# A change to a kernel

A Trainium2 kernel in Tile for eight cores. Each change is traced through the code before it is run; then its result is given, and at the end why.

## The inputs

From the reference program:

~~~python
D_MODEL = 1024
BATCH = 1
SEQ = 1024
DEPTH = 1
CHUNK = 64
N_LEFT_CHUNKS = 8
BAND = (N_LEFT_CHUNKS + 1) * CHUNK
REL_CLIP = 256
D_MIX = D_MODEL
HEAD_DIM = 64
D_RWKV = D_MIX // 2
D_ATTN = D_MIX - D_RWKV
H_RWKV = D_RWKV // HEAD_DIM
H_ATTN = D_ATTN // HEAD_DIM
DECAY_LORA = 64
AAA_LORA = 64
GATE_LORA = 128
D_FF = ((8 * D_MODEL // 3 + 127) // 128) * 128
N_RWKV_COLS = 3 * D_RWKV + DECAY_LORA + AAA_LORA + GATE_LORA
N_IN_COLS = N_RWKV_COLS + 3 * D_ATTN
N_MOD = 9
NORM_EPS = 1e-6
QK_EPS = 1e-6
LNX_EPS = 64e-5
kernel_name = "hybrid_rwkv7_chunkattn_macaron_adaln"
_first_inputs = setup_float32
~~~

The reference program's inputs, by name, type and shape, before any split over the cores:

~~~text
x: bfloat16 [1, 1024, 1024]
c: bfloat16 [1, 1024]
w_ada: bfloat16 [1, 1024, 9216]
b_ada: bfloat16 [1, 9216]
norm1_g: bfloat16 [1, 1024]
ffn1_w1: bfloat16 [1, 1024, 2816]
ffn1_w3: bfloat16 [1, 1024, 2816]
ffn1_w2: bfloat16 [1, 2816, 1024]
norm2_g: bfloat16 [1, 1024]
w_in: bfloat16 [1, 1024, 3328]
mu_shift: bfloat16 [1, 1792]
w0: bfloat16 [1, 512]
w_decay_up: bfloat16 [1, 64, 512]
a0: bfloat16 [1, 512]
w_a_up: bfloat16 [1, 64, 512]
w_g_up: bfloat16 [1, 128, 512]
k_k: bfloat16 [1, 512]
k_a: bfloat16 [1, 512]
r_k: bfloat16 [1, 8, 64]
lnx_g: bfloat16 [1, 512]
lnx_b: bfloat16 [1, 512]
q_norm_g: bfloat16 [1, 64]
k_norm_g: bfloat16 [1, 64]
rel_bias: bfloat16 [1, 8, 513]
w_out: bfloat16 [1, 1024, 1024]
norm3_g: bfloat16 [1, 1024]
ffn2_w1: bfloat16 [1, 1024, 2816]
ffn2_w3: bfloat16 [1, 1024, 2816]
ffn2_w2: bfloat16 [1, 2816, 1024]
~~~

## The kernel

This version passes the check below.

~~~python
import contextlib
from concourse import mybir, bass
from concourse.masks import make_identity
from concourse.kernels.custom_comms import mesh
BF = mybir.dt.bfloat16
F32 = mybir.dt.float32
H = mybir.dt.float16
I32 = mybir.dt.int32
U8 = mybir.dt.uint8
A = mybir.AluOpType
ACT = mybir.ActivationFunctionType
AX = mybir.AxisListType
ALL = ("core_a", "core_b", "hbm")
G8 = [list(range(8))]
DEC = 0.30326532985631671
def input_shard_spec():
    h1 = (None, ALL)
    return {
        "ffn1_w1": (None, None, ALL), "ffn1_w3": (None, None, ALL), "ffn1_w2": (None, ALL, None),
        "ffn2_w1": (None, None, ALL), "ffn2_w3": (None, None, ALL), "ffn2_w2": (None, ALL, None),
        "w0": h1, "a0": h1, "k_k": h1, "k_a": h1, "lnx_g": h1, "lnx_b": h1,
        "w_decay_up": (None, None, ALL), "w_a_up": (None, None, ALL), "w_g_up": (None, None, ALL),
        "r_k": (None, ALL, None), "rel_bias": (None, ALL, None),
    }
def kernel(tc, ins, outs):
    nc = tc.nc
    V, S, P, T = nc.vector, nc.scalar, nc.gpsimd, nc.tensor
    out = outs[0]
    with tc.sbuf_pool(name="const", bufs=1) as cp, tc.sbuf_pool(name="work", bufs=2) as wp, \
            tc.sbuf_pool(name="one", bufs=1) as op, \
            tc.tile_pool(name="mm", bufs=2, space=bass.MemoryType.PSUM) as pmm, \
            tc.tile_pool(name="mx", bufs=4, space=bass.MemoryType.PSUM) as pmx, \
            tc.tile_pool(name="sc", bufs=1, space=bass.MemoryType.PSUM) as psc:
        _body(tc, nc, V, S, P, T, ins, out, cp, wp, op, pmm, pmx, psc)
class _Drive:
    def __init__(self, streams):
        self.T, self.done = 0.0, {}
        self.live = [[g(self.done), 0.0, None, p] for p, g in enumerate(streams)]
    def run(self, until=None):
        T, done, live = self.T, self.done, self.live
        while live and until not in done:
            T = self.step(T, done, live)
        self.T = T
    def step(self, T, done, live):
        ok = [x for x in live if x[2] is None or x[2] in done]
        for x in ok:
            if x[2] is not None:
                x[1] = max(x[1], done[x[2]])
                x[2] = None
        assert ok
        rdy = [x for x in ok if x[1] <= T + 1e-9]
        if not rdy:
            T = min(x[1] for x in ok)
            return T
        x = min(rdy, key=lambda y: y[3])
        done["now"] = x[1]
        try:
            r = next(x[0])
        except StopIteration:
            live.remove(x)
            return T
        if isinstance(r, str):
            x[2] = r
        elif isinstance(r, int):
            x[3] = r
        else:
            T += r[0]
            x[1] = T + r[1]
        for k in [k for k in done if done[k] is None]:
            done[k] = x[1]
        return T
def _body(tc, nc, V, S, P, T, ins, out, cp, wp, op, pmm, pmx, psc):
    first = contextlib.ExitStack()
    first.enter_context(tc.manual_schedule())
    sync = nc.sync
    pid = nc.sync.partition_id()
    def ct(shape, dt, name):
        return cp.tile(shape, dt, name=name)
    vec = ct([128, 128], BF, "vec")
    vecc = ct([8, 128], BF, "vecc")
    S.dma_start(out=vecc[:], in_=ins["c"][0].rearrange("(b p) -> b p", p=128))
    wbig = ct([128, 9216], BF, "wbig")
    wada1 = wbig[:, 0:2048].rearrange("p (b c) -> p b c", b=8)
    wada2 = wbig[:, 2048:9216].rearrange("p (b c) -> p b c", b=8)
    wout = wbig[:, 0:8192].rearrange("p (b c) -> p b c", b=8)
    sync.dma_start(out=wada1, in_=ins["w_ada"][0].rearrange("(b p) c -> p b c", p=128)[:, :, bass.ds(pid * 256, 256)])
    S.dma_start(out=vec[0:8, :], in_=ins["norm1_g"][0].rearrange("(b p) -> b p", p=128))
    S.dma_start(out=vec[8:16, :], in_=ins["norm2_g"][0].rearrange("(b p) -> b p", p=128))
    S.dma_start(out=vec[16:24, :], in_=ins["norm3_g"][0].rearrange("(b p) -> b p", p=128))
    S.dma_start(out=vec[24:96, :], in_=ins["b_ada"][0].rearrange("(b p) -> b p", p=128))
    S.dma_start(out=vec[96:98, :], in_=ins["mu_shift"][0, 1536:1792].rearrange("(b p) -> b p", p=128))
    bufX = [ct([128, 4096], BF, f"bufX{h}") for h in range(2)]
    bufN = [ct([128, 4096], BF, f"bufN{h}") for h in range(2)]
    xt = [b[:].rearrange("p (b d) -> p b d", b=4) for b in bufX]
    for b in range(4):
        sync.dma_start(out=xt[0][:, b, :], in_=ins["x"][0, b * 128:(b + 1) * 128, :])
    w1s, w3s, w2s = [], [], []
    for i in (1, 2):
        w1s.append(w1s[0] if w1s else ct([128, 8, 352], BF, "w1"))
        w3s.append(w3s[0] if w3s else ct([128, 8, 352], BF, "w3"))
        w2s.append(w2s[0] if w2s else ct([128, 3, 1024], BF, "w2"))
    def load_w13(i, eng=sync):
        w1, w3 = w1s[i], w3s[i]
        eng.dma_start(out=w1[:], in_=ins[f"ffn{i+1}_w1"][0].rearrange("(b p) c -> p b c", p=128))
        eng.dma_start(out=w3[:], in_=ins[f"ffn{i+1}_w3"][0].rearrange("(b p) c -> p b c", p=128))
    def load_w2(i, eng=sync):
        w2 = w2s[i]
        eng.dma_start(out=w2[:, 0:2, :], in_=ins[f"ffn{i+1}_w2"][0, 0:256].rearrange("(b p) c -> p b c", p=128))
        eng.dma_start(out=w2[0:96, 2, :], in_=ins[f"ffn{i+1}_w2"][0, 256:352])
    n1T = [None, None]
    def rsqrt(x, n, p=128, tag="", width=16):
        t = wp.tile([128, width], I32, name="rs_t" + tag)
        y = wp.tile([128, width], F32, name="rs_y" + tag)
        a = wp.tile([128, width], F32, name="rs_a" + tag)
        V.tensor_single_scalar(t[0:p, 0:n], x.bitcast(I32), 1, A.logical_shift_right)
        V.tensor_scalar(y[0:p, 0:n].bitcast(I32), t[0:p, 0:n], -1.0, float(0x5F3759DF), A.mult, A.add)
        for _ in range(2):
            V.tensor_tensor(a[0:p, 0:n], y[0:p, 0:n], y[0:p, 0:n], A.mult)
            V.scalar_tensor_tensor(a[0:p, 0:n], a[0:p, 0:n], -0.5, x, A.mult, A.mult)
            V.scalar_tensor_tensor(y[0:p, 0:n], a[0:p, 0:n], 1.5, y[0:p, 0:n], A.add, A.mult)
        return y
    ident = ct([128, 128], BF, "ident")
    make_identity(nc, ident[:])
    identh = ct([128, 128], H, "identh")
    V.tensor_copy(identh[:], ident[:])
    onesb = ct([128, 128], BF, "onesb")
    P.memset(onesb[:], 1.0)
    selff = ct([128, 2], F32, "selff")
    P.memset(selff[:], 0.0)
    P.memset(selff[0:64, 0:1], 1.0)
    P.memset(selff[64:128, 1:2], 1.0)
    vT = ct([128, 106], F32, "vT")
    pv = pmx.tile([128, 8], BF, name="px")
    T.transpose(pv[:], vecc[:], ident[0:8, 0:8])
    V.tensor_copy(vT[:, 0:8], pv[:])
    thc = ct([128, 8], F32, "thc")
    S.activation(thc[:], vT[:, 0:8], ACT.Tanh, scale=0.5)
    cs = ct([128, 8], BF, "cs")
    V.scalar_tensor_tensor(cs[:], thc[:], 1.0, vT[:, 0:8], A.add, A.mult)
    omu = ct([128, 2], F32, "omu")
    def vec_rest():
        pv2 = pmx.tile([128, 128], BF, name="px")
        T.transpose(pv2[:, 0:98], vec[0:98, :], ident[0:98, 0:98])
        V.tensor_copy(vT[:, 8:106], pv2[:, 0:98])
        V.tensor_scalar(omu[:], vT[:, 104:106], -1.0, 1.0, A.mult, A.add)
    mod = ct([128, 72], F32, "mod")
    mods = {}
    gs1 = ct([128, 8], F32, "gs1")
    sh1 = mod[:, 0:8]
    def ada(wt, nb, j0):
        ps = pmx.tile([128, 512], F32, name="px")
        for j in range(nb):
            for kb in range(8):
                T.matmul(ps[:, j:j + 1], wt[:, kb, j * 128:(j + 1) * 128], cs[:, kb:kb + 1], start=kb == 0, stop=kb == 7)
            if (j + 1) % 2 == 0:
                yield 1.3, 0
        mine = ct([128, nb], F32, f"mod_m{j0}")
        V.tensor_copy(mine[:], ps[:, 0:nb])
        mods[j0] = mine
        yield 0, 0
        ev = ct([128, 8, nb], F32, f"mod_e{j0}")
        mesh.tile_mesh_allgather_device(tc, ev[:], mine[:], "R p f -> S p R f", replica_groups=G8)
        V.scalar_tensor_tensor(mod[:, j0:j0 + 8 * nb], ev[:].rearrange("p r f -> p (r f)"), 0.5, vT[:, 32 + j0:32 + j0 + 8 * nb], A.mult, A.add)
    def gains(i, col):
        g = gs1 if i == 1 else ct([128, 8], F32, f"gs{i}")
        V.scalar_tensor_tensor(g[:], mod[:, col:col + 8], 1.0, vT[:, 8 * i:8 * i + 8], A.add, A.mult)
        return g
    def norm1(h):
        nT = bufN[h][:].bitcast(H).rearrange("p (k t) -> p k t", k=8)
        n1T[h] = nT
        ssq = ct([128, 4], F32, f"ssq{h}")
        xh = xt[h].bitcast(H)
        junk, junk2 = bufN[h][:, 0:1024], bufN[h][:, 1024:2048]
        for b in range(4):
            if b % 2 == 0:
                S.activation(junk, xt[h][:, b, :], ACT.Square, scale=1.0 / 32, accum_out=ssq[:, b:b + 1])
            else:
                V.tensor_tensor_reduce(junk2, xt[h][:, b, :], xt[h][:, b, :], 1.0 / 1024, 0.0, A.mult, A.add, ssq[:, b:b + 1])
            if h:
                yield 0, 0.6
        if h == 0:
            yield "modc"
        xe = ct([128, 4], F32, f"xe{h}")
        V.tensor_scalar(xe[:], ssq[:], 1e-6, None, A.add)
        rs = rsqrt(xe[:], 4)
        if h:
            yield 0, 1.5
        for b in range(4):
            if b % 2 or h == 0:
                V.tensor_scalar(xh[:, b, :], xt[h][:, b, :], rs[:, b:b + 1], None, A.mult)
            else:
                S.activation(xh[:, b, :], xt[h][:, b, :], ACT.Copy, scale=rs[:, b:b + 1])
            if h:
                yield 0, 0.5
        if h == 0:
            yield "mod1"
        for kp in range(4):
            ps = pmx.tile([128, 2, 512], H, name="px")
            for k in range(2):
                for b in range(4):
                    T.transpose(ps[:, k, b * 128:(b + 1) * 128], xh[:, b, (2 * kp + k) * 128:(2 * kp + k + 1) * 128], identh[:])
            for k in range(2):
                kb = 2 * kp + k
                if k == 0:
                    S.activation(nT[:, kb, :], ps[:, k, :], ACT.Identity, scale=gs1[:, kb:kb + 1], bias=sh1[:, kb:kb + 1])
                else:
                    V.tensor_scalar(nT[:, kb, :], ps[:, k, :], gs1[:, kb:kb + 1], sh1[:, kb:kb + 1], A.mult, A.add)
            yield 0.6, (0.6 if h and kp < 3 else 0.0)
    pk = [ct([128, 4, 384], H, f"pk{h}") for h in range(2)]
    lblast = ct([128, 2], H, "lblast")
    KT = ct([128, 8, 128], H, "KT")
    xo = pk[1][:].rearrange("p a b -> p (a b)")[:, 0:1024].bitcast(BF)
    extz = KT[0:1].rearrange("p a b -> p (a b)")[:, 0:512].bitcast(BF)
    win = ct([128, 8, 6, 64], BF, "win")
    wlo = ct([128, 8, 256], BF, "wlo")
    m1 = ct([128, 128], F32, "m1")
    m2 = ct([128, 128], F32, "m2")
    shi = ct([128, 128], BF, "shi")
    e127 = ct([128, 128], BF, "e127")
    mGf = bufN[1][:, 1024:1536].rearrange("p (q t) -> p q t", q=4)
    mG = ct([128, 4, 128], U8, "mG")
    kk_b = ct([128, 64], BF, "kk_b")
    ka_b = ct([128, 64], BF, "ka_b")
    rk_b = ct([128, 64], BF, "rk_b")
    gng_b = ct([128, 64], BF, "gng_b")
    gnb_b = ct([128, 64], BF, "gnb_b")
    gcb = ct([128, 2], BF, "gcb")
    gcol = ct([128, 2], F32, "gcol")
    mu_b = ct([128, 3, 64], BF, "mu_b")
    lup = ct([128, 128], BF, "lup")
    V.memset(lup[:], 0.0)
    lbias = ct([128, 128], BF, "lbias")
    V.memset(lbias[:], 0.0)
    wg = ct([128, 64], BF, "wg")
    extc = ct([1, 1], F32, "extc")
    hank = ct([128, 640], BF, "hank")
    bias = ct([128, 640], BF, "bias")
    def bulk_loads():
        load_w13(0)
        sync.dma_start(out=xt[1], in_=ins["x"][0, 512:1024, :].rearrange("(b p) d -> p b d", p=128))
        sync.dma_start(out=wada2, in_=ins["w_ada"][0].rearrange("(b p) c -> p b c", p=128)[:, :, bass.ds(2048 + pid * 896, 896)])
        load_w2(0)
        sync.dma_start(out=xo[0:64, :], in_=ins["x"][0, bass.ds(pid * 64, 64), :])
        sync.dma_start(out=xo[64:128, :], in_=ins["x"][0, bass.ds(512 + pid * 64, 64), :])
        sync.dma_start(out=wlo[:], in_=ins["w_in"][0].rearrange("(b p) c -> p b c", p=128)[:, :, 1536:1792])
        sync.dma_start(out=kk_b[:], in_=ins["k_k"][0].partition_broadcast(128))
        sync.dma_start(out=ka_b[:], in_=ins["k_a"][0].partition_broadcast(128))
        sync.dma_start(out=rk_b[:], in_=ins["r_k"][0, 0].partition_broadcast(128))
        sync.dma_start(out=gng_b[:], in_=ins["lnx_g"][0].partition_broadcast(128))
        sync.dma_start(out=gnb_b[:], in_=ins["lnx_b"][0].partition_broadcast(128))
        sync.dma_start(out=gcb[0:64, 0:1], in_=ins["q_norm_g"][0].rearrange("(p o) -> p o", o=1))
        sync.dma_start(out=gcb[0:64, 1:2], in_=ins["k_norm_g"][0].rearrange("(p o) -> p o", o=1))
        for j in range(3):
            sync.dma_start(out=mu_b[:, j, :], in_=ins["mu_shift"][0, bass.ds(j * 512 + pid * 64, 64)].partition_broadcast(128))
        sync.dma_start(out=lup[0:64, 0:64], in_=ins["w_decay_up"][0])
        sync.dma_start(out=lup[64:128, 64:128], in_=ins["w_a_up"][0])
        sync.dma_start(out=lbias[0:1, 0:64], in_=ins["w0"][:, :])
        sync.dma_start(out=lbias[0:1, 64:128], in_=ins["a0"][:, :])
        sync.dma_start(out=wg[:], in_=ins["w_g_up"][0])
        sync.dma_start(out=ext[0:1, 0:513], in_=ins["rel_bias"][0])
        for j in range(6):
            off = (0, 512, 1024, 1792, 2304, 2816)[j]
            sync.dma_start(out=win[:, :, j, :], in_=ins["w_in"][0].rearrange("(b p) c -> p b c", p=128)[:, :, bass.ds(off + pid * 64, 64)])
    def load_wout():
        sync.dma_start(out=wout[0:64, :, :], in_=ins["w_out"][0, 0:512].rearrange("(r p) d -> p r d", p=64))
        sync.dma_start(out=wout[64:128, :, :], in_=ins["w_out"][0, 512:1024].rearrange("(r p) d -> p r d", p=64))
    def pool_consts():
        def tri(dst, base, cm, step, cmp, fill):
            P.affine_select(out=dst, in_=dst, pattern=[[step, 128]], compare_op=cmp, fill=fill, base=base, channel_multiplier=cm)
        for m, strict in ((m1, 0), (m2, 1)):
            P.memset(m[0:64, :], 0.0)
            P.memset(m[64:128, :], -DEC)
            P.affine_select(out=m[0:64, :], in_=m[0:64, :], pattern=[[1, 128]], compare_op=A.is_ge, fill=DEC, base=-strict, channel_multiplier=-1)
            P.affine_select(out=m[64:128, :], in_=m[64:128, :], pattern=[[1, 128]], compare_op=A.is_ge, fill=0.0, base=-64 - strict, channel_multiplier=-1)
        P.memset(shi[:], 0.0)
        tri(shi[:], 0, 1, -1, A.not_equal, -1.0)
        tri(shi[:], 1, 1, -1, A.not_equal, 1.0)
        P.memset(e127[:], 0.0)
        P.affine_select(out=e127[:, 0:1], in_=e127[:, 0:1], pattern=[[0, 1]], compare_op=A.not_equal, fill=1.0, base=-127, channel_multiplier=1)
        P.memset(mGf, 1.0)
        for q in range(4):
            P.affine_select(out=mGf[:, q, :], in_=mGf[:, q, :], pattern=[[1, 128]], compare_op=A.is_ge, fill=0.0, base=-(1 - q % 2), channel_multiplier=-1)
        V.tensor_copy(mG[:], mGf)
    def zero_persist(h):
        d = persist[h]
        P.memset(d["Gsb"][:], 0.0)
        P.memset(d["LX"][:, :, 0:128], 0.0)
        P.memset(d["QP"][:, :, 64:128], 0.0)
        P.memset(d["KP"][:, :, 64:128], 0.0)
        P.memset(d["TM"][:, 1024:1088], 0.0)
        P.memset(d["St"][:], 0.0)
        P.memset(d["AT"][:, 4, :], 0.0)
    def param_prep():
        px = pmx.tile([128, 8, 128], BF, name="px")
        for kb in range(8):
            T.transpose(px[:, kb, :], xo[:, kb * 128:(kb + 1) * 128], ident[:])
        V.tensor_copy(xoT[:], px[:])
        V.memset(gcol[64:128, :], 1.0)
        V.tensor_scalar(gcol[0:64, 0:1], gcb[0:64, 0:1], 8.0, None, A.mult)
        V.tensor_copy(gcol[0:64, 1:2], gcb[0:64, 1:2])
        V.tensor_copy(extc[:], ext[0:1, 512:513])
        V.memset(extz, 0.0)
        V.tensor_scalar(ext[0:1, 513:1024], extz[0:1, 0:511], extc[0:1, 0:1], None, A.add)
        extd = nc.dram_tensor("extd", [1024], BF)
        sync.dma_start(out=extd[:].unsqueeze(0), in_=ext)
        sync.dma_start(out=hank[:], in_=bass.AP(extd, 129, [[1, 128], [1, 640]]))
    FB = ((0, 128), (128, 128), (256, 96))
    def ffn(i, h, rhs_of, gq, res):
        w1, w3, w2 = w1s[i], w3s[i], w2s[i]
        yield -2 + h if i == 0 else 10 + h
        hT = wp.tile([128, 3, 512], BF, name="hT")
        for f, (f0, fn) in enumerate(FB):
            if i == 0 and h == 0 and f == 1:
                lateb["done"]["s1"] = None
            if i == 0 and h == 0 and f == 2:
                yield from ada2()
            p1 = pmm.tile([128, 512], F32, name="mm")
            for kb in range(8):
                T.matmul(p1[0:fn, :], w1[:, kb, f0:f0 + fn], rhs_of(kb), start=kb == 0, stop=kb == 7)
                if kb == 3:
                    yield 1.0, 0
            th = wp.tile([128, 512], F32, name="th")
            S.activation(th[0:fn, :], p1[0:fn, :], ACT.Tanh, scale=0.5)
            yield 1.0, 0
            p3 = pmm.tile([128, 512], F32, name="mm")
            for kb in range(8):
                T.matmul(p3[0:fn, :], w3[:, kb, f0:f0 + fn], rhs_of(kb), start=kb == 0, stop=kb == 7)
                if kb == 3:
                    yield 1.0, 0
            u = wp.tile([128, 512], F32, name="u")
            V.scalar_tensor_tensor(u[0:fn, :], th[0:fn, :], 1.0, p1[0:fn, :], A.add, A.mult)
            V.tensor_tensor(hT[0:fn, f, :], u[0:fn, :], p3[0:fn, :], A.mult)
            yield 1.0, (1.5 if f == 2 else 0)
            if i == 0 and h == 0 and f == 2:
                ada2_end()
                param_prep()
                zero_persist(1)
        pbuf, rbuf = bufX[h], bufN[h]
        pbt, rbt = (pbuf[:].bitcast(H), rbuf[:].bitcast(H)) if i == 0 else (pbuf[:], rbuf[:])
        gq = lateb[gq]
        nq = 2 if (i, h) == (1, 1) else 1
        nd = 8 // nq
        sl = lambda q: slice(q * 4096 // nq, (q + 1) * 4096 // nq)
        recv = []
        for q in range(nq):
            part = pbt[:, sl(q)].rearrange("p (s d t) -> p s d t", s=8, d=nd)
            for dl in range(nd):
                db = q * nd + dl
                po = pmm.tile([128, 512], F32, name="mm")
                for f, (f0, fn) in enumerate(FB):
                    T.matmul(po[:], w2[0:fn, f, db * 128:(db + 1) * 128], hT[0:fn, f, :], start=f == 0, stop=f == 2)
                pov = po[:].rearrange("p (s t) -> p s t", s=8)
                if db % 2 == 0:
                    S.activation(part[:, :, dl, :], pov, ACT.Copy, scale=gq[:, db:db + 1])
                else:
                    V.tensor_scalar(part[:, :, dl, :], pov, gq[:, db:db + 1], None, A.mult)
                yield 0.75, 0
            if q == nq - 1:
                if i == 0 and h == 1:
                    lateb["done"]["phase2"] = None
                yield -10 + h
            rq = rbt[:, sl(q)].rearrange("p (s f) -> p s f", s=8)
            mesh.tile_mesh_alltoall_device(tc, rq, part.rearrange("p s d t -> p s (d t)"), replica_groups=G8)
            recv.append(rq)
        yield 0, 5.0
        for rq in recv:
            ps = pmx.tile([128, 512], F32, name="px")
            for r in range(8):
                T.matmul(ps[:, 0:64 * nd], ident[:], rq[:, r, :], start=r == 0, stop=r == 7)
            res["ps"] = ps
            yield 1.7, 0
    def bc8(v):
        return v.unsqueeze(2).to_broadcast([128, 8, 64])
    def norm_own(hT, gs, sh, dst):
        sq = wp.tile([128, 8, 64], BF, name="no_sq")
        S.activation(sq[:], hT[:], ACT.Square, scale=1.0 / 32)
        t1 = wp.tile([128, 8, 64], F32, name="no_t1")
        P.tensor_tensor(t1[:], hT[:], bc8(gs), A.mult)
        yield 0, 0.8
        ps = pmx.tile([128, 512], F32, name="px")
        for b in range(8):
            T.matmul(ps[:, 0:64], onesb[:], sq[:, b, :], start=b == 0, stop=b == 7)
        xe = wp.tile([128, 64], F32, name="no_xe")
        V.tensor_scalar(xe[:], ps[:, 0:64], 1e-6, None, A.add)
        yield 0.5, 0.5
        rs = rsqrt(xe[:], 64, tag="o", width=64)
        yield 0, 2.2
        V.tensor_tensor(t1[:], t1[:], rs[:].unsqueeze(1).to_broadcast([128, 8, 64]), A.mult)
        V.tensor_tensor(dst, t1[:], bc8(sh), A.add)
        yield 0, 1.5
    xoT = ct([128, 8, 128], BF, "xoT")
    Send = ct([64, 64], F32, "Send")
    h1T = [ct([128, 8, 64], F32, f"h1T{h}") for h in range(2)]
    h2T = h1T
    persist = []
    for h in range(2):
        d = dict(
            Gsb=ct([128, 4, 512], BF, f"Gsb_{h}"), LX=ct([128, 4, 256], BF, f"LX0_{h}"),
            QP=ct([128, 4, 128], H, f"QP_{h}"), KP=ct([128, 4, 128], H, f"KP_{h}"),
            TM=ct([128, 1088], BF, f"TM_{h}"), St=ct([128, 4, 64], BF, f"St_{h}"), AT=ct([128, 5, 64], BF, f"AT_{h}"),
        )
        persist.append(d)
    ext = persist[1]["Gsb"][0:1].rearrange("p a b -> p (a b)")[:, 0:1024]
    def mixer(h, n2, loa, st, done):
        d = persist[h]
        Gsb, LX, QP, KP, St, AT = (d[k] for k in ("Gsb", "LX", "QP", "KP", "St", "AT"))
        yield 2 if h else -3
        pkh = pk[h]
        st["ycat"] = wp.tile([128, 4, 128], BF, name="ycat")
        rkt = op.tile([128, 4, 128], H, name="rkt")
        TM = d["TM"][:, 0:1024].rearrange("p (q c k) -> p q c k", q=4, c=4)
        TMf = d["TM"]
        vv = wp.tile([128, 4, 64], H, name="vv")
        stk = lambda q, c: TMf[:, (4 * q + c) * 64:(4 * q + c) * 64 + 128]
        dmu = op.tile([128, 4, 192], H, name="dmu")
        sqs = op.tile([128, 3, 4, 64], BF, name="sqs")
        ssq = op.tile([128, 12], F32, name="ssqm")
        ssq3 = ssq[:].rearrange("p (j b) -> p j b", j=3)
        lmx = op.tile([128, 2, 512], H, name="lmx")
        sg = wp.tile([128, 512], H, name="sg")
        thz = op.tile([128, 4, 128], F32, name="thz")
        lw1 = op.tile([128, 4, 64], F32, name="lw1")
        av = op.tile([128, 4, 64], H, name="av")
        Ee = op.tile([128, 4, 64], BF, name="Ee")
        Em = op.tile([128, 4, 64], BF, name="Em")
        Ep = op.tile([128, 4, 64], BF, name="Ep")
        e01 = wp.tile([64, 8], F32, name="e01")
        def w_in(tb):
            ps = pmx.tile([128, 512], F32, name="px")
            for kb in range(8):
                T.matmul(ps[:, 0:384], n2[:, tb * 128:(tb + 1) * 128, kb], win[:, kb, :, :].rearrange("p j c -> p (j c)"), start=kb == 0, stop=kb == 7)
            S.copy(pkh[:, tb, :], ps[:, 0:384])
        def lora_in():
            lm4 = lmx[:].rearrange("p j (r t) -> p j r t", r=8)
            lo5 = loa[:].rearrange("p r (j a t) -> p j a r t", j=2, a=2)
            V.tensor_tensor(lm4[:, 0, :, 1:64], lo5[:, 0, 0, :, 1:64], lo5[:, 0, 1, :, 0:63], A.add)
            V.tensor_tensor(lm4[:, :, 1:8, 0], lo5[:, :, 0, 1:8, 0], lo5[:, :, 1, 0:7, 63], A.add)
            if h:
                V.tensor_tensor(lm4[:, :, 0, 0], lo5[:, :, 0, 0, 0], lblast[:], A.add)
            else:
                V.tensor_copy(lm4[:, :, 0, 0], lo5[:, :, 0, 0, 0])
                V.tensor_copy(lblast[:], lo5[:, :, 1, 7, 63])
            S.activation(lmx[0:64, 0, :], lmx[0:64, 0, :], ACT.Tanh)
            V.tensor_tensor(lm4[:, 1, :, 1:64], lo5[:, 1, 0, :, 1:64], lo5[:, 1, 1, :, 0:63], A.add)
        def lora_up():
            pz = pmx.tile([128, 4, 128], F32, name="px")
            for tb in range(4):
                T.matmul(pz[:, tb, :], lmx[:, 0, tb * 128:(tb + 1) * 128], lup[:], start=True, stop=False)
                T.matmul(pz[:, tb, :], onesb[:], lbias[:], start=False, stop=True)
            S.activation(thz[:], pz[:], ACT.Tanh, scale=0.5)
            V.tensor_scalar(lw1[:], thz[:, :, 0:64], 1.0, None, A.add)
            V.tensor_scalar(av[:], thz[:, :, 64:128], 0.5, 0.5, A.mult, A.add)
        def decay():
            pD = pmx.tile([128, 2, 4, 64], F32, name="px")
            T.matmul(pD[:, 0], m1[:], lw1[:], start=True, stop=True)
            T.matmul(pD[:, 1], m2[:], lw1[:], start=True, stop=True)
            S.activation(Ep[:], pD[:, 1], ACT.Exp)
            S.activation(Ee[:], pD[:, 0], ACT.Exp)
            S.activation(Em[:], pD[:, 0], ACT.Exp, scale=-1.0)
            pH = pmx.tile([128, 512], F32, name="px")
            for c in range(4):
                T.matmul(pH[0:64, 2 * c:2 * c + 2], lw1[:, c, :], selff[:], start=True, stop=True)
            S.activation(e01[:], pH[0:64, 0:8], ACT.Exp, scale=-DEC)
        def shift(pr):
            ps = pmx.tile([128, 512], F32, name="px")
            psv = ps[:, 0:384].rearrange("p (a c) -> p a c", a=2)
            for a in range(2):
                tb = 2 * pr + a
                prev = pkh[:, tb - 1, 0:192] if tb else (pk[0][:, 3, 0:192] if h else None)
                T.matmul(psv[:, a, :], shi[:], pkh[:, tb, 0:192], start=True, stop=prev is None)
                if prev is not None:
                    T.matmul(psv[:, a, :], e127[:], prev, start=False, stop=True)
            V.tensor_tensor(dmu[:, 2 * pr:2 * pr + 2, :], psv, mu_b[:].rearrange("p j c -> p (j c)").unsqueeze(1).to_broadcast([128, 2, 192]), A.mult)
        def qk_sq(pr):
            b = slice(2 * pr, 2 * pr + 2)
            qk = pkh[:, b, 192:320].rearrange("p b (j c) -> p j b c", j=2)
            P.tensor_tensor(sqs[:, 1:3, b], qk, qk, A.mult)
            V.tensor_reduce(ssq3[:, 1:3, b], sqs[:, 1:3, b], AX.X, A.add)
        w_in(0)
        lora_in()
        yield 1.4, 0
        w_in(1)
        yield 1.4, 0
        lora_up()
        S.activation(sg[:], lmx[:, 1, :], ACT.Tanh, scale=0.5)
        V.tensor_scalar(sg[:], sg[:], 0.5, 0.5, A.mult, A.add)
        w_in(2)
        if h:
            yield 2.0, 0
            yield "pre0"
        shift(0)
        qk_sq(0)
        yield (0.4 if h else 2.4), 0
        decay()
        yield 1.8, 0
        w_in(3)
        yield 1.4, 0.5
        shift(1)
        qk_sq(1)
        V.tensor_tensor(rkt[:], dmu[:, :, 0:128], pkh[:, :, 0:128], A.add)
        V.tensor_tensor(vv[:], dmu[:, :, 128:192], pkh[:, :, 128:192], A.add)
        yield 0.5, 0.8
        rr, kr = rkt[:, :, 0:64], rkt[:, :, 64:128]
        kkr = op.tile([128, 4, 64], H, name="kkr")
        V.tensor_tensor(kkr[:], kr, kk_b[:].unsqueeze(1).to_broadcast([128, 4, 64]), A.mult)
        V.tensor_tensor(sqs[:, 0], kkr[:], kkr[:], A.mult)
        V.tensor_reduce(ssq[:, 0:4], sqs[:, 0], AX.X, A.add)
        xe = op.tile([128, 12], F32, name="xem")
        V.tensor_scalar(xe[:, 0:4], ssq[:, 0:4], 1e-24, None, A.max)
        V.tensor_scalar(xe[:, 4:12], ssq[:, 4:12], 64e-6, None, A.add)
        rn = rsqrt(xe[:], 12, tag="m")
        st["rn"] = rn
        done[f"pre{h}"] = None
        yield 0, 1.0
        def bc4(v):
            return v.unsqueeze(2).to_broadcast([128, 4, 64])
        kkn = op.tile([128, 4, 64], H, name="kkn")
        V.tensor_tensor(kkn[:], kkr[:], bc4(rn[:, 0:4]), A.mult)
        V.scalar_tensor_tensor(TM[:, 0], kkn[:], -1.0, Ep[:], A.mult, A.mult)
        S.copy(LX[:, :, 128:192], TM[:, 0])
        V.tensor_tensor(TM[:, 1], rr, Ee[:], A.mult)
        bv0 = op.tile([128, 4, 64], H, name="bv0")
        V.tensor_tensor(bv0[:], kkn[:], av[:], A.mult)
        V.tensor_tensor(TM[:, 2], bv0[:], Em[:], A.mult)
        t1 = op.tile([128, 4, 64], H, name="km_t")
        V.scalar_tensor_tensor(t1[:], av[:], 1.0, ka_b[:].unsqueeze(1).to_broadcast([128, 4, 64]), A.subtract, A.mult)
        km = op.tile([128, 4, 64], H, name="km")
        V.scalar_tensor_tensor(km[:], t1[:], 1.0, kr, A.add, A.mult)
        V.tensor_tensor(TM[:, 3], km[:], Em[:], A.mult)
        yield 0, 2.5
        rkk = op.tile([128, 4, 64], H, name="rkk")
        P.tensor_tensor(rkk[:], rr, rk_b[:].unsqueeze(1).to_broadcast([128, 4, 64]), A.mult)
        bpr = op.tile([128, 4, 64], F32, name="bpr")
        P.tensor_tensor(bpr[:], rkk[:], km[:], A.mult)
        yield 0, 0.5
        pT = pmx.tile([128, 2, 4, 128], BF, name="px")
        for pr in range(2):
            for q in range(4):
                T.transpose(pT[:, pr, q, :], stk(q, 2 * pr), ident[:])
        TT = wp.tile([128, 2, 4, 128], BF, name="TT")
        S.copy(TT[:, 0], pT[:, 0])
        V.tensor_copy(TT[:, 1], pT[:, 1])
        yield 0.8, 0.9
        for c in range(4):
            pr, R = c // 2, slice(64 * (c % 2), 64 * (c % 2) + 64)
            pG = pmx.tile([128, 512], F32, name="px")
            T.matmul(pG[:, 0:256], TT[R, pr, 2, :], TT[R, pr, 0:2, :], start=True, stop=True)
            T.matmul(pG[:, 256:512], TT[R, pr, 3, :], TT[R, pr, 0:2, :], start=True, stop=True)
            V.copy_predicated(Gsb[:, c, :], mG[:].rearrange("p q t -> p (q t)"), pG[:])
            yield 0.3, (1.0 if c == 3 else 0)
        pL = pmx.tile([128, 4, 128], BF, name="px")
        for c in range(4):
            T.transpose(pL[:, c, :], Gsb[:, c, 0:128], ident[:])
        V.tensor_copy(LX[:, :, 0:128], pL[:])
        bon = op.tile([128, 4], F32, name="bon")
        V.tensor_reduce(bon[:], bpr[:], AX.X, A.add)
        bvt = wp.tile([128, 4, 64], F32, name="bvt")
        P.tensor_tensor(bvt[:], vv[:], bc4(bon[:]), A.mult)
        P.tensor_tensor(bvt[:], bvt[:], gnb_b[:].unsqueeze(1).to_broadcast([128, 4, 64]), A.add)
        pZ = pmx.tile([128, 4, 64], F32, name="px")
        for c in range(4):
            T.matmul(pZ[:, c, :], Gsb[:, c, 256:384], vv[:, c, :], start=True, stop=True)
        S.copy(LX[:, :, 192:256], pZ[:])
        yield 0.6, 0.8
        curLX, curG = LX, None
        for j in range(7):
            Gj = (lambda c: Gsb[:, c, 0:128]) if j == 0 else (lambda c, g=curG: g[:, c, :])
            lo = 0 if j < 5 else 128
            nLX = wp.tile([128, 4, 256], BF, name="nLX")
            pX = pmx.tile([128, 4, 128], F32, name="px")
            for c in range(4):
                T.matmul(pX[:, c, :], Gj(c), curLX[:, c, 128:256], start=True, stop=True)
            if j < 6:
                pG = pmx.tile([128, 4, 128], F32, name="px")
                for c in range(4):
                    T.matmul(pG[:, c, :], curLX[:, c, 0:128], Gj(c), start=True, stop=True)
                nG = wp.tile([128, 4, 128], BF, name="nG")
                S.copy(nG[:], pG[:])
            if lo == 0:
                pL = pmx.tile([128, 4, 128], F32, name="px")
                for c in range(4):
                    T.matmul(pL[:, c, :], Gj(c), curLX[:, c, 0:128], start=True, stop=True)
                S.copy(nLX[:, :, 0:128], pL[:])
            V.tensor_tensor(nLX[:, :, 128:256], pX[:], curLX[:, :, 128:256], A.add)
            yield 0.8, 1.0
            curLX = nLX
            if j < 6:
                curG = nG
        WU = lambda c: curLX[:, c, 128:256]
        Uc = lambda c: curLX[:, c, 192:256]
        pA = pmx.tile([128, 4, 64], F32, name="px")
        for c in range(4):
            T.matmul(pA[:, c, :], WU(c), TM[:, 2, c, :], start=True, stop=False)
            T.matmul(pA[:, c, :], ident[:], ident[:, 0:64], start=False, stop=True)
        S.copy(AT[:, 0:4, :], pA[:])
        yield 0.5, 0
        pQ = pmx.tile([128, 4, 128], F32, name="px")
        for c in range(4):
            T.matmul(pQ[:, c, :], WU(c), Gsb[:, c, 128:256], start=True, stop=False)
            T.matmul(pQ[:, c, :], stk(1, c), ident[:], start=False, stop=True)
        Qt = wp.tile([128, 4, 128], BF, name="Qt")
        S.copy(Qt[:], pQ[:])
        yield 0.5, 0.8
        if h:
            yield "send"
            V.tensor_scalar(St[0:64, 0, :], Send[:], e01[:, 0:1], None, A.mult)
        pS = pmx.tile([128, 4, 64], F32, name="px")
        for c in range(4):
            first = (h == 0 and c == 0)
            T.matmul(pS[:, c, :], stk(2, c), Uc(c), start=True, stop=False)
            T.matmul(pS[:, c, :], stk(3, c), vv[:, c, :], start=False, stop=first)
            if not first:
                T.matmul(pS[:, c, :], AT[:, c:c + 2, :], St[:, c, :], start=False, stop=True)
            if c < 3:
                V.tensor_scalar(St[0:64, c + 1, :], pS[0:64, c, :], e01[:, 2 * c + 1:2 * c + 2], e01[:, 2 * c + 2:2 * c + 3], A.mult, A.mult)
                yield 0.2, 0.4
            elif h == 0:
                V.tensor_scalar(Send[:], pS[0:64, c, :], e01[:, 2 * c + 1:2 * c + 2], None, A.mult)
        if h == 0:
            done["send"] = None
        if h:
            yield 0.2, 0.5
        pY = pmx.tile([128, 4, 64], F32, name="px")
        for c in range(4):
            T.matmul(pY[:, c, :], Gsb[:, c, 128:256], Uc(c), start=True, stop=False)
            T.matmul(pY[:, c, :], Gsb[:, c, 384:512], vv[:, c, :], start=False, stop=False)
            T.matmul(pY[:, c, :], Qt[:, c, :], St[:, c, :], start=False, stop=True)
        if h:
            done["phase3"] = None
            yield 0.5, 0.5
        st6 = op.tile([128, 4, 6], F32, name="st6")
        mv = op.tile([128, 4, 2], F32, name="mv")
        for c in range(4):
            V.bn_stats(st6[:, c, :], pY[:, c, :])
            V.bn_aggr(mv[:, c, :], st6[:, c, :])
        ve = op.tile([128, 4], F32, name="ve")
        V.tensor_scalar(ve[:], mv[:, :, 1], 64e-5, None, A.add)
        rg = rsqrt(ve[:], 4, tag="m")
        yn = op.tile([128, 4, 64], F32, name="yn")
        for c in range(4):
            V.tensor_scalar(yn[:, c, :], pY[:, c, :], mv[:, c, 0:1], rg[:, c:c + 1], A.subtract, A.mult)
        V.tensor_tensor(yn[:], yn[:], gng_b[:].unsqueeze(1).to_broadcast([128, 4, 64]), A.mult)
        V.tensor_tensor(yn[:], yn[:], bvt[:], A.add)
        if h:
            yield 0, 2.5
        pg = pmx.tile([128, 4, 64], F32, name="px")
        for c in range(4):
            T.matmul(pg[:, c, :], sg[:, c * 128:(c + 1) * 128], wg[:], start=True, stop=True)
        ycat = st["ycat"]
        V.tensor_tensor(ycat[:, :, 0:64], yn[:], pg[:], A.mult)
        if h:
            yield 0.3, 0.8
        else:
            yield 1.0, 2.0
        yield f"att{h}"
        pyT = pmx.tile([128, 512], BF, name="px")
        for tb in range(4):
            T.transpose(pyT[:, tb * 128:(tb + 1) * 128], ycat[:, tb, :], ident[:])
        yT = op.tile([128, 8, 64], BF, name="yT")
        S.copy(yT[:].rearrange("p s t -> p (s t)"), pyT[:])
        st["yT"] = yT
        yield 0.5, 0.6
    def attention(h, st, done):
        yield f"pre{h}"
        if h == 0:
            V.tensor_copy(bias[:, ::-1], hank[:])
            V.memset(bias[0:64, 576:640], -1e30)
            V.memset(bias[64:128, 0:64], -1e30)
        pkh, rn, ycat, QP, KP = pk[h], st["rn"], st["ycat"], persist[h]["QP"], persist[h]["KP"]
        def bc4(v):
            return v.unsqueeze(2).to_broadcast([128, 4, 64])
        V.tensor_tensor(QP[:, :, 0:64], pkh[:, :, 192:256], bc4(rn[:, 4:8]), A.mult)
        V.tensor_tensor(KP[:, :, 0:64], pkh[:, :, 256:320], bc4(rn[:, 8:12]), A.mult)
        yield 0, 1.2
        pqk = pmx.tile([128, 2, 4, 128], H, name="px")
        for tb in range(4):
            T.transpose(pqk[:, 0, tb, :], QP[:, tb, :], identh[:])
            T.transpose(pqk[:, 1, tb, :], KP[:, tb, :], identh[:])
        QT = op.tile([128, 4, 128], H, name="QT")
        S.activation(QT[:], pqk[:, 0], ACT.Copy, scale=gcol[:, 0:1])
        S.activation(KT[:, 4 * h:4 * h + 4, :], pqk[:, 1], ACT.Copy, scale=gcol[:, 1:2])
        done[f"kt{h}"] = None
        yield 0.8, 0.8
        if h:
            yield "kt0"
        for tb in range(4):
            b = 4 * h + tb
            k0 = max(0, b - 4)
            nk = b - k0 + 1
            n = nk * 128
            ps = psc.tile([128, 1024], F32, name="sc")
            n1 = min(n, 512)
            T.matmul(ps[:, 0:n1], QT[:, tb, :], KT[:, k0:k0 + n1 // 128, :], start=True, stop=True)
            if n > 512:
                T.matmul(ps[:, 512:640], QT[:, tb, :], KT[:, k0 + 4, :], start=True, stop=True)
            sN = wp.tile([128, 640], F32, name="sN")
            nm = wp.tile([128, 1], F32, name="nm")
            V.tensor_tensor_reduce(sN[:, 0:n], ps[:, 0:n], bias[:, 640 - n:640], -1.0, 1e38, A.add, A.min, nm[:])
            pr = wp.tile([128, 640], H, name="pr")
            ss = wp.tile([128, 1], F32, name="ss")
            S.activation(pr[:, 0:n], sN[:, 0:n], ACT.Exp, scale=-1.0, bias=nm[:], accum_out=ss[:])
            yield 0.4, 2.6
            pt = pmx.tile([128, 1024], H, name="px")
            for k in range(nk):
                T.transpose(pt[:, k * 128:(k + 1) * 128], pr[:, k * 128:(k + 1) * 128], identh[:])
            PT = wp.tile([128, 640], H, name="PT")
            V.tensor_copy(PT[:, 0:n], pt[:, 0:n])
            yield 0.4, 0.6
            po = pmx.tile([128, 512], F32, name="px")
            for k in range(nk):
                kb = k0 + k
                T.matmul(po[:, 0:64], PT[:, k * 128:(k + 1) * 128], pk[kb // 4][:, kb % 4, 320:384], start=k == 0, stop=k == nk - 1)
            rec = wp.tile([128, 1], F32, name="rec")
            V.reciprocal(rec[:], ss[:])
            S.activation(ycat[:, tb, 64:128], po[:, 0:64], ACT.Copy, scale=rec[:])
            yield 0.4, 0
        done[f"att{h}"] = None
        yield 0, 0
    def stage1(h):
        res = {}
        yield from ffn(0, h, lambda kb: n1T[h][:, kb, :], "gq1", res)
        V.tensor_tensor(h1T[h][:], res["ps"][:].rearrange("p (b t) -> p b t", b=8), xoT[:, :, 64 * h:64 * h + 64], A.add)
        yield 0, 1.0
        n2o = op.tile([128, 64, 8], H, name="n2o")
        loo = op.tile([128, 4, 64], H, name="loo")
        yield from norm_own(h1T[h], lateb["gs2"], lateb["sh2"], n2o[:].rearrange("p t b -> p b t"))
        bufn2 = bufX[h][:].bitcast(H)
        n2d = bufn2.rearrange("p (r f) -> p r f", r=8)
        loa = op.tile([128, 8, 256], H, name="loa")
        with tc.collective(replica_groups=G8, shared_outs=[n2d, loa[:]], sems=2) as cc:
            s0, s1 = cc.sems
            cc.remote_dma_broadcast_einops(n2d, n2o[:].rearrange("p t b -> p (t b)"), remote_sem=s0, repeat="R p f -> S p R f")
            pl = pmx.tile([128, 2, 64], F32, name="px")
            for j in range(2):
                for kb in range(8):
                    T.matmul(pl[:, j, :], wlo[:, kb, j * 128:(j + 1) * 128], n2o[:, :, kb], start=kb == 0, stop=kb == 7)
            for j in range(2):
                V.tensor_scalar(loo[:, 2 * j, :], pl[:, j, :], omu[:, j:j + 1], None, A.mult)
                V.tensor_scalar(loo[:, 2 * j + 1, :], pl[:, j, :], vT[:, 104 + j:105 + j], None, A.mult)
            cc.remote_dma_broadcast_einops(loa[:], loo[:].rearrange("p j t -> p (j t)"), remote_sem=s1, repeat="R p f -> S p R f")
            cc.wait_inc(s0, 16, acquire=[n2d])
            cc.wait_inc(s1, 16, acquire=[loa[:]])
        yield 0.7, 5.0
        n2s[h] = (bufn2.rearrange("p (t b) -> p t b", b=8), loa)
    def stage3(h, yT):
        yield -10 + h
        yr = op.tile([128, 8, 64], BF, name="yr")
        mesh.tile_mesh_alltoall_device(tc, yr[:], yT[:], replica_groups=G8)
        yield 0, 2.0
        ps = pmx.tile([128, 8, 64], F32, name="px")
        for db in range(8):
            for r in range(8):
                T.matmul(ps[:, db, :], wout[:, r, db * 128:(db + 1) * 128], yr[:, r, :], start=r == 0, stop=r == 7)
            if db % 2:
                yield 0.8, 0
        t = wp.tile([128, 8, 64], F32, name="no_t1")
        V.tensor_tensor(t[:], ps[:], bc8(lateb["g2"]), A.mult)
        V.tensor_tensor(h2T[h][:], t[:], h1T[h][:], A.add)
        yield 0, 1.6
        n3o = op.tile([128, 8, 64], BF, name="n3o")
        yield from norm_own(h2T[h], lateb["gs3"], lateb["sh3"], n3o[:])
        n3a = bufN[h][:].rearrange("p (r f) -> p r f", r=8)
        mesh.tile_mesh_allgather_device(tc, n3a, n3o[:].rearrange("p b t -> p (b t)"), "R p f -> S p R f", replica_groups=G8)
        yield 0, 4.5
        n3s[h] = n3a
    def stage4(h):
        if h == 0:
            yield "phase3"
        n3a, res = n3s[h], {}
        g = ffn(1, h, lambda kb: n3a[:, :, kb * 64:(kb + 1) * 64], "gq3", res)
        nq = 1 + h
        nd = 8 // nq
        fab = bufN[0] if h else bufX[0]
        for q in range(nq):
            while "ps" not in res:
                yield next(g)
            h3 = op.tile([128, 8, 64], BF, name="h3")
            V.tensor_tensor(h3[:, 0:nd, :], res.pop("ps")[:, 0:64 * nd].rearrange("p (b t) -> p b t", b=nd), h2T[h][:, q * nd:(q + 1) * nd, :], A.add)
            yield 0, 0.8
            pf = pmx.tile([128, 512], BF, name="px")
            hd = nd // 2
            for b in range(nd):
                R = slice(64 * (b // hd), 64 * (b // hd) + 64)
                T.transpose(pf[R, (b % hd) * 128:(b % hd + 1) * 128], h3[:, b, :], ident[:])
            w = 128 * hd
            fo = wp.tile([128, 512], BF, name="fo")
            V.tensor_copy(fo[:, 0:w], pf[:, 0:w])
            fa = fab[:, 8 * w * q:8 * w * (q + 1)].rearrange("p (r f) -> p r f", r=8)
            mesh.tile_mesh_allgather_device(tc, fa, fo[:, 0:w], "R p f -> S p R f", replica_groups=G8)
            for z in range(2):
                d0 = q * 128 * nd + z * w
                (sync if z else S).dma_start(out=out[0, 512 * h:512 * h + 512, d0:d0 + w].rearrange("(r p) d -> p r d", p=64), in_=fa[64 * z:64 * z + 64])
            yield 0.6, 0
    n2s, n3s, lateb = {}, {}, {}
    sts = [{}, {}]
    def ada2():
        g = ada(wada2, 7, 16)
        for _ in range(4):
            yield next(g)
        lateb["gen"] = g
    def ada2_end():
        next(lateb["gen"], None)
        lateb["gs2"], lateb["gs3"] = gains(2, 32), gains(3, 56)
        lateb["sh2"], lateb["g2"], lateb["sh3"] = mod[:, 24:32], mod[:, 40:48], mod[:, 48:56]
        for n, c in (("gq1", 16), ("gq3", 64)):
            lateb[n] = ct([128, 8], F32, n)
            V.tensor_scalar(lateb[n][:], mod[:, c:c + 8], 0.25, None, A.mult)
    def main(h, done):
        lateb["done"] = done
        if h == 0:
            pass
        else:
            yield "s1"
            yield -5
            yield from norm1(1)
        yield from stage1(h)
        if h:
            for w in (w1s[1][:, 0, 0:2], wout[:, 0, 0:2], w2s[1][:, 0, 0:2]):
                V.tensor_copy(w, n2s[1][1][:, 0, 0:2])
            load_wout()
            load_w13(1)
            load_w2(1)
        yield from mixer(h, *n2s[h], sts[h], done)
        yield from stage3(h, sts[h]["yT"])
        yield from stage4(h)
    g1 = ada(wada1, 2, 0)
    next(g1)
    next(g1)
    V.tensor_copy(w1s[0][:, 0, 0:2], mods[0][:])
    bulk_loads()
    vec_rest()
    ng = norm1(0)
    next(ng)
    next(ng)
    next(g1, None)
    gains(1, 8)
    for _ in ng:
        pass
    pool_consts()
    zero_persist(0)
    drive = _Drive([lambda d: main(0, d), lambda d: attention(0, sts[0], d), lambda d: main(1, d), lambda d: attention(1, sts[1], d)])
    drive.run("phase2")
    first.close()
    with tc.manual_schedule(engines={mybir.EngineType.SP, mybir.EngineType.Pool}):
        drive.run("phase3")
    with tc.manual_schedule():
        drive.run()
~~~

## The check

Each version is built for the chip and then run in the instruction-level simulator with its race detector on. The run must end, and the outputs must be finite and agree with the reference within bounds. A version can fail by a data race, a semaphore race, a deadlock, NaN or inf, wrong values, a read of memory that it has not written, or a refusal by the build. The simulator fills memory that was never written with NaN and refuses most reads of bytes that still belong to an earlier tile. Tile gives a tile its slot at its first write; tiles of one tag take their slots in the order in which the code first writes them, while other ready work may be reordered; a deadlock over slots is found when the kernel is built. The race detector takes semaphore waits and drains, with what follows from them, as order. Queue order serves between TensorE's matmuls and transposes, except in the row-tile case below; on another engine it does not order a compute instruction's write after an earlier compute instruction's read, whatever the distance. It also counts as data races, when nothing orders them, two engines on one PSUM bank and 32-partition quadrant, reads included; two matmuls from different row tiles of one tiling mode into one bank and quadrant; and two Pool instructions in which different Q7 cores both read or both write the same 16 partitions, the cores being counted from each operand's start partition. A wait on an engine's compute instruction covers its earlier compute instructions. Most reads of SBUF or PSUM bytes last written under another tensor's name are refused, padding included.

## Change 1, to the kernel above

~~~diff
--- before.py
+++ after.py
@@ -109,15 +109,8 @@
         eng.dma_start(out=w2[0:96, 2, :], in_=ins[f"ffn{i+1}_w2"][0, 256:352])
     n1T = [None, None]
     def rsqrt(x, n, p=128, tag="", width=16):
-        t = wp.tile([128, width], I32, name="rs_t" + tag)
         y = wp.tile([128, width], F32, name="rs_y" + tag)
-        a = wp.tile([128, width], F32, name="rs_a" + tag)
-        V.tensor_single_scalar(t[0:p, 0:n], x.bitcast(I32), 1, A.logical_shift_right)
-        V.tensor_scalar(y[0:p, 0:n].bitcast(I32), t[0:p, 0:n], -1.0, float(0x5F3759DF), A.mult, A.add)
-        for _ in range(2):
-            V.tensor_tensor(a[0:p, 0:n], y[0:p, 0:n], y[0:p, 0:n], A.mult)
-            V.scalar_tensor_tensor(a[0:p, 0:n], a[0:p, 0:n], -0.5, x, A.mult, A.mult)
-            V.scalar_tensor_tensor(y[0:p, 0:n], a[0:p, 0:n], 1.5, y[0:p, 0:n], A.add, A.mult)
+        P.tensor_scalar(y[0:p, 0:n], x, -0.5, None, A.pow)
         return y
     ident = ct([128, 128], BF, "ident")
     make_identity(nc, ident[:])
~~~

### Trace

1. The diff has one hunk, inside `rsqrt`. It drops tiles `rs_t*` and `rs_a*` from pool `wp` (two tags per suffix "", "o" and "m") and eight VectorE instructions. It keeps `y` under `rs_y*`, fp32 `[128, width]`, and writes it with one `P.tensor_scalar(y[0:p, 0:n], x, -0.5, None, A.pow)`. No PSUM bank, explicit semaphore or shape changes. Four calls are affected: `norm1`, `norm_own`, and two in `mixer` (`rn`, `rg`).

2. Is each operand legal on GpSimd, which cannot touch PSUM by the Trainium skill's PSUM page? `x` is `xe` from `ct` in `norm1`, `xe` from `wp` in `norm_own`, `xe` from `op` ("xem") and `ve` from `op`. All lie in SBUF and are fp32. `norm_own` reads its PSUM tile with `V.tensor_scalar(xe[:], ps[:, 0:64], ...)`, so PSUM stays on VectorE. `mv` is SBUF too. Memory placement is legal in all four calls.

3. Is `pow` an operation that Pool may run? The Trainium skill does not say which ALU operations Pool's tensor-scalar form takes. It describes the cores as running software kernels, one per opcode, with fp32 for ordinary elementwise work. The exponent is an immediate and the second scalar is None, an ordinary form. Nothing printed refuses it; this remains a residue of uncertainty.

4. Are all bytes of `x` written first? In `norm1`, trips b=0..3 fill `ssq[:, 0..3]`, alternating `S.activation` and `V.tensor_tensor_reduce`, then `xe[:]` has 4 columns and n=4. In `norm_own`, `xe` is 64 wide with n=64, width=64. In `mixer`, `xe[:, 0:4]` and `xe[:, 4:12]` cover n=12; `ve` covers 4. Reads of `y` are `rs[:, b]`, `rs[:]` (64 of 64), `rn[:, 0:12]` and `rg[:, 0..3]`. Every column read has been written.

5. Do the values agree? The old code computed x^-0.5 from the 0x5F3759DF seed with two Newton steps; the new one asks for the same function. The bases are positive: sums of squares plus 1e-6, a max with 1e-24, plus 64e-6, plus 64e-5. The smallest, 1e-24, gives 1e12, finite in fp32, and multiplies a `kkr` that is then near zero, as before. No zero or negative base arises.

6. What orders the new engine crossing? Removed were only VectorE instructions; `x` was written by VectorE and `y` then read by VectorE or ScalarE. Now Pool needs a wait on VectorE, and the readers need waits on Pool. Tile records these accesses by tile and generates the semaphores, the manual schedule included: other crossings, such as `P.tensor_tensor(bpr...)` followed by `V.tensor_reduce(bon...)`, are likewise written without explicit waits. Slot reuse of `rs_y*` becomes a Pool write after VectorE/ScalarE reads, tracked as a release.

7. Can different Q7 cores collide? Every call has p=128 with input and output starting at partition 0, so core k reads and writes its own 16 partitions. `P.tensor_tensor(t1[:], hT[:], ...)` also starts at 0, and no later Pool instruction reads `y`. The core rule is met between these instructions.

8. Can Pool, in manual order, deadlock? During start-up, the second `next(ng)` issues the h=0 rsqrt, then `next(g1, None)` issues the all-gather; rsqrt depends only on the x loads, `ssq` and `xe`, not on that collective. Later, an rsqrt may sit behind a collective of the other half, but that collective's inputs were traced earlier, and the eight cores trace one order. Its own `xe` was also traced before it. No edge points from an earlier Pool instruction to a later one.

9. Does slot order of `rs_ym` make one? The two slots take rn and rg in trace order. `rn` of half 0 is read by `attention(0)` right after "pre0", and half 1 stops at `yield "pre0"` before its own `rn`. The last possible read, `bc4(rn[:, 8:12])`, comes in that same first step of attention; `rg` comes only after the chunk loop. The third slot request therefore finds earlier-traced readers. Tags and order are unchanged.

10. Space only shrinks: `rs_t` and `rs_a` are gone. VectorE loses neighbours, and no printed line relied on their drains.

11. The riskiest new access is Pool's read of `xe` written by VectorE, closed by Tile's tracked dependency on `V.tensor_scalar(xe[:], ...)`. The remaining doubt is a build refusal of `A.pow` on Pool, which no line supports. The forecast is a pass.

Verdict before the run: it passes the check (chance of passing: 84 in 100).

### Result

The version was refused by the build.

~~~text
AssertionError: tensor_scalar on nc.gpsimd: op0=pow and op1=bypass must each be one of bypass, add, subtract, mult, max, min, is_equal, is_gt, is_ge, is_le, is_lt, the Pool engine's TENSOR_SCALAR op set (neuron-cc: NCC_IXCG966 "Instruction engine check failed (Pool)"; a bit-vector op pair is a Vector-engine-only form there, NCC_IBIR766). not_equal and the bit-vector ops run on nc.vector.tensor_scalar; divide, pow, mod and abs_max on neither engine's tensor_scalar
~~~

## Trying a fix

The message refuses a tensor_scalar on nc.gpsimd with op0=pow and op1=bypass. Change 1 brings it in: `P.tensor_scalar(y[0:p, 0:n], x, -0.5, None, A.pow)`. Pool's listed set holds add, subtract, mult, max, min and comparisons, but no pow. Renaming the engine would not help, since the message says pow runs on neither engine's tensor_scalar. The first traced call is in `norm1`; `norm_own`, `rn` and `rg` share the helper, and no other printed line uses `A.pow`. A repair has to supply x to the power -0.5 from legal operations, without the dropped seed, Newton steps and two tiles. The Trainium skill's ScalarE page gives a VectorE reciprocal followed by a Sqrt ACTIVATE. Patching the helper serves all four calls.

~~~diff
--- before.py
+++ after.py
@@ -111,5 +111,6 @@
     def rsqrt(x, n, p=128, tag="", width=16):
         y = wp.tile([128, width], F32, name="rs_y" + tag)
-        P.tensor_scalar(y[0:p, 0:n], x, -0.5, None, A.pow)
+        V.reciprocal(y[0:p, 0:n], x)
+        S.activation(y[0:p, 0:n], y[0:p, 0:n], ACT.Sqrt)
         return y
     ident = ct([128, 128], BF, "ident")
~~~

No pow remains. `V.reciprocal` is already used for `rec`, and Sqrt is a listed function. All bases are positive; the floor 1e-24 gives 1e24 and then 1e12, both finite in fp32. Every `x` is traced before its root, so the VectorE to ScalarE crossing points only backwards, and Tile supplies its waits. `rs_y` keeps its VectorE first write. The new risks are the table error of Sqrt and switches of table set, both small against bf16 data. Chance of passing: 88 in 100.

The patched version passed the check.

The run confirms that the build takes the reciprocal and Sqrt pair and that the outputs stay within bounds; the patched version was not run on a chip. The patch cures the fault and gives up Pool: the result now takes VectorE and ScalarE. The forecast's "`rs_y` keeps its VectorE first write" is false of the failing version, where Pool wrote first. "Both small against bf16 data" does not fit a table switch, which is no error in the data.

## Why change 1 failed

The rule that decides the case is that an ALU operation must belong to the set of the instruction and engine that issue it. It comes from the build's message alone, and an ordinary operand form does not stand in for it. Before the change `rsqrt` was safe because it ran wholly on VectorE, with a shift, multiplies and adds, and asked no engine for a power.

The trace in hindsight. Step 3 went wrong. It leaned on "an ordinary form. Nothing printed refuses it", so an unproved operation counted as allowed. Step 11 named the right doubt, a build refusal of `A.pow` on Pool, but dismissed it with "which no line supports". What the printed code could show was a warning: in the kernel before the change no Pool line uses `tensor_scalar`, and the passing `rsqrt` spends eight VectorE instructions on a result one `pow` would give. None of this proves the refusal; the operation set itself must be known.

Step 2 checked only where the operands lie and which dtype they have, not the operation. Step 9's slot account also omits that `attention` of half 1 reads `rn` as well, at `bc4(rn[:, 4:8])`; this has no bearing on the result. The ordering and core checks in steps 6 and 7 were not run for this version, since no program was built, and the pass of the patched version does not test them, since its `rsqrt` no longer uses Pool.

To carry over. When a change puts a new ALU operation into a `tensor_scalar`, on Pool or on VectorE, check it against the operation set of that instruction on that engine. `pow` is in neither engine's set; a reciprocal on VectorE followed by a Sqrt on ScalarE passed in its place.
